# A change to a kernel

A Trainium2 kernel in Tile. Each change is traced through the code before it is run; then its result is given, and at the end why.

## The inputs

From the reference program:

~~~python
D_MODEL = 1024
BATCH = 1
SEQ = 512
DEPTH = 2
N_MIXERS = 2
N_MLA = (DEPTH + 1) // 2
N_HGRN = DEPTH // 2
MLA_HEADS = 8
MLA_Q_LORA = 512
MLA_KV_LORA = 256
MLA_NOPE = 128
MLA_ROPE = 64
MLA_V = 128
ROPE_BASE = 10000.0
ATTN_BLOCK = 128
HGRN_HEADS = 8
HGRN_DK = D_MODEL // HGRN_HEADS
HGRN_DV = D_MODEL // HGRN_HEADS
HGRN_CHUNK = 32
D_FF = 4 * D_MODEL
EPS = 1e-6
DEPTH_2 = 1
HEAD_DIM = 64
DSA_HEADS = 16
DSA_KV_DIM = 64
IDX_HEADS = 8
IDX_DIM = 32
DSA_TOPK = 256
NSA_HEADS = 16
NSA_KV_HEADS = 2
NSA_GROUP = NSA_HEADS // NSA_KV_HEADS
CMP_BLOCK = 32
CMP_STRIDE = 16
SEL_BLOCK = 64
SEL_TOPN = 4
WINDOW = 512
SSD_INNER = 2 * D_MODEL
SSD_HEAD_DIM = 64
SSD_HEADS = SSD_INNER // SSD_HEAD_DIM
SSD_GROUPS = 4
SSD_HPG = SSD_HEADS // SSD_GROUPS
SSD_STATE = 128
SSD_CONV_DIM = SSD_INNER + 2 * SSD_GROUPS * SSD_STATE
CONV_WIDTH = 4
SSD_CHUNK = 128
D_FF_2 = 4 * D_MODEL
Q_BLOCK = 128
NEG = -1e30
D_IN = sum(IN_SPLITS)
_drawn_inputs = setup_inputs
def setup_inputs(seed=0):
    out = dict(first_inputs(seed))
    for name, value in second_inputs(seed + 1).items():
        if name != "x":
            out[name + "_2"] = value
    return out
def setup_inputs(seed=0):
    import zlib
    import numpy as np
    out = dict(_drawn_inputs(seed))
    spreads = {}
    factors = {'hgrn_lb_logits': 8.0,
     'norm1_g_2': 6.174,
     'dsa_q_norm_2': 8.0,
     'dsa_k_norm_2': 8.0,
     'nsa_q_norm_2': 8.0,
     'nsa_k_norm_2': 8.0,
     'nsa_cmp_pos_2': 8.0,
     'ssd_conv_b_2': 8.0,
     'ssd_d_2': 8.0,
     'ssd_norm_g_2': 8.0,
     'norm2_g_2': 4.874}
    for name, (base, spread) in spreads.items():
        noise = np.random.default_rng([zlib.crc32(name.encode()), seed]).standard_normal(out[name].shape)
        drawn = base * np.exp(spread * noise) if base else spread * noise
        out[name] = jnp.asarray(drawn.astype(out[name].dtype))
    for name, factor in factors.items():
        out[name] = (out[name] * factor).astype(out[name].dtype)
    return out
~~~

## The kernel

This version passes the check below. Parts that the changes do not touch are left out, as marked.

~~~python
import math
from contextlib import ExitStack, nullcontext
import numpy as np
import concourse.bass as bass
import concourse.tile as tile
from concourse import mybir
from concourse._compat import with_exitstack
from concourse.masks import make_identity
F32 = mybir.dt.float32
F32R = mybir.dt.float32r
I32 = mybir.dt.int32
U32 = mybir.dt.uint32
# ... lines 13 to 15 left out
PSUM = bass.MemoryType.PSUM
S, D, NT, KD = 512, 1024, 4, 8
DFF = 4096
EPS = 1e-6
NEG = -1e30
# ... lines 21 to 23 left out
def bc_rows(src, n, p=128):
    return bass.AP(tensor=src.tensor, offset=src.offset, ap=[[0, p], [1, n]])
class Kern:
    def __init__(self, tc, ctx, A, out):
        self.tc, self.nc, self.A, self.out = tc, tc.nc, A, out
        self.ctx = ctx
        self.cst = self.pool("cst", 1)
        self.sml = self.pool("sml", 4)
        self.main = ctx.enter_context(ExitStack())
        self.open_main(NB8, NWC)
        self.psum = ctx.enter_context(ExitStack())
# ... lines 35 to 40 stand in the diff
    def pool(self, name, bufs, ctx=None, **kw):
        return (ctx or self.ctx).enter_context(self.tc.tile_pool(name=name, bufs=bufs, reuse_waits="tile", **kw))
    def open_main(self, nb, nw):
        self.main.close()
        self.big = self.pool("big", nb, self.main)
# ... lines 46 to 54 left out
    def soon(self, on):
        return self.tc.high_priority(offset=SOON) if on else nullcontext()
    def four_banks(self):
# ... lines 58 to 60 left out
        return [self.sbank() for _ in range(s)] + [self.obank() for _ in range(o)] + [self.bank() for _ in range(4 - s - o)]
# ... lines 62 to 72 left out
    def sbank(self):
        return self.ss.tile([128, 512], F32, name="psc", tag="ss")
    def tbank(self, dt=F32):
        return self.tp.tile([128, 512], dt, name="pt", tag="tp")
    def consts(self):
        nc, cst = self.nc, self.cst
        self.ident = cst.tile([128, 128], F32, name="ident")
        make_identity(nc, self.ident)
        self.identr = cst.tile([128, 128], F32R, name="identr")
        nc.vector.tensor_copy(self.identr, self.ident)
        self.cm = cst.tile([128, 512], F32, name="cm")
        nc.gpsimd.memset(self.cm, 0.0)
        nc.gpsimd.affine_select(self.cm[:, 384:], self.cm[:, 384:], pattern=[[-1, 128]],
                                compare_op=ALU.is_ge, fill=-NEG, base=0, channel_multiplier=1)
# ... lines 87 to 95 left out
        self.nc.scalar.activation(t, src, AF.Tanh, scale=0.5)
# ... lines 97 to 106 left out
        for _ in range(3):
# ... lines 108 to 118 left out
    def cols_to_parts(self, pool, src, n, dst):
        nc = self.nc
        r = pool.tile([128, 128], F32, name="c2p", tag="c2p", bufs=1)
        nc.sync.dma_start(r[:n], bass.AP(tensor=src.tensor, offset=src.offset, ap=[[128, n], [1, 128]]))
        t = self.tbank()
        nc.tensor.transpose(t[:, :n], r[:n], self.ident[:n, :n])
        nc.vector.tensor_copy(dst, t[:, :n])
# ... lines 126 to 153 left out
    def dense_a(self, W, cols, X, nk, evac, halves=False, fill=False):
        nc = self.nc
        Wv = W.rearrange("(k p) n -> p k n", p=128)
        wr, wc = (self.fwr, self.fwc) if fill else (self.wr, self.wc)
        per = max(1, (1024 if fill else 2048) // (nk * 128))
        i = 0
        wait = []
        while i < len(cols):
            g = 1
            while g < per and i + g < len(cols) and cols[i + g][0] == cols[i + g - 1][0] + 128:
                g += 1
            c0 = cols[i][0]
            last = cols[i + g - 1][1]
            with self.soon(fill):
                r = self.raw(Wv[:, :, c0:c0 + (g - 1) * 128 + last], wr)
            for j in range(g):
                m = cols[i + j][1]
                with self.soon(fill):
                    w = self.chunk(r[:, :, j * 128:j * 128 + m], wc, early=halves and i + j < EA)
                p = self.bank()
                def products(a, b, p=p, w=w, m=m):
                    for k in range(nk):
                        self.mm3(p[:m, a:b], w[:, 0, k], w[:, 1, k], X(k, 0)[:, a:b], X(k, 1)[:, a:b],
                                 k == 0, k == nk - 1)
                def rest(n, p=p, m=m, products=products):
                    products(256, 512)
                    evac(n, p[:m])
                if halves:
                    products(0, 256)
                    wait.append(lambda n=i + j, rest=rest: rest(n))
                    continue
                products(0, 512)
                with self.soon(fill):
                    evac(i + j, p[:m])
            i += g
        if halves:
            self.finish_late()
            for f in wait:
                f()
# ... lines 193 to 226 left out
        for tb in range(NT):
            evac(tb, ps[tb][:, :n])
    def section(self, W, k0, X, nk, evac, bridge=None, pools=(None, None)):
# ... lines 230 to 267 left out
        for _ in self.section(*args, **kw):
# ... lines 269 to 271 left out
        for tb in range(NT):
# ... lines 273 to 277 left out
        for tb in range(NT):
# ... lines 279 to 281 left out
        for tb in range(NT):
# ... lines 283 to 288 left out
        for tb in range(NT):
# ... lines 290 to 312 left out
        for tb in range(NT):
# ... lines 314 to 322 left out
    def add_to(self, acc, first, scale=None):
# ... lines 324 to 332 left out
    def bridge(self, st, acc, g_out, g_in, alloc=None, xn=None):
# ... lines 334 to 342 left out
        sums, xt, todo = {}, [], []
# ... lines 344 to 352 left out
        def half(tb, c):
# ... lines 354 to 380 left out
            if tb == NT - 1:
                while todo:
                    todo.pop(0)()
        def move(tb):
            if not xt:
                xt.extend([(alloc or self.b8)([4, S], F32R, "xT") for _ in range(2)] for _ in range(2))
            self.transposed(xn(tb) if acc is None else acc(tb), KD, lambda k0, k1, hl: xt[hl][k0 // 4], tb)
        return half, move, lambda k, hl: xt[hl][k // 4][:, k % 4]
    def mlp(self, X, w1, w2, g_out, g_next, alloc=None):
        nc = self.nc
        self.banks(4, 2, 0, 2)
        with ExitStack() as st:
            tmp = self.pool("mlpt", 2, st)
            bridge = None
            acc = None
            for s in range(8):
                hT = [self.b8([4, S], F32R, "hT") for _ in range(2)]
                def evac(i, p):
                    r = tmp.tile([128, S], F32, name="r")
                    f = tmp.tile([128, S], F32, name="f")
                    nc.scalar.activation(r, p, AF.Relu)
                    nc.vector.scalar_tensor_tensor(f, p, 0.0, r, op0=ALU.max, op1=ALU.mult)
                    nc.scalar.copy(hT[0][:, i], f)
                    nc.vector.tensor_sub(hT[1][:, i], f, hT[0][:, i])
                self.dense_a(w1, [(s * 512 + i * 128, 128) for i in range(4)], X, KD, evac, halves=(s == 0))
# ... lines 406 to 415 left out
    def softmax(self, pool, score, mask, gate=None):
        nc = self.nc
        out = []
        mn, sm, rc = (self.small(4, n) for n in ("mn", "sm", "rc"))
        for b in range(4):
            W = 128 * (b + 1)
            p = pool.tile([128, W], F32, name=f"p{b}", tag=f"p{b}", bufs=self.pbufs)
            ps = self.sbank()
            score(b, ps[:, :W], W)
            nc.vector.tensor_tensor_reduce(out=p, in0=ps[:, :W], in1=mask(b, W), scale=1.0, scalar=BIG, op0=ALU.add,
# ... lines 426 to 435 stand in the diff
        nc = self.nc
        for kb in range(4):
            W = 512 - 128 * kb
            t = self.tbank()
            for b in range(kb, 4):
                nc.tensor.transpose(t[:, (b - kb) * 128:(b - kb + 1) * 128],
                                    p[b][:, kb * 128:kb * 128 + 128], self.ident)
# ... lines 443 to 446 left out
    def pv2(self, pool, p, v, po, start, stop):
        nc = self.nc
        for kb in range(4):
            W = 512 - 128 * kb
            t = self.tbank()
            for b in range(kb, 4):
                nc.tensor.transpose(t[:, (b - kb) * 128:(b - kb + 1) * 128],
                                    p[b][:, kb * 128:kb * 128 + 128], self.ident)
# ... lines 455 to 459 left out
    def fold(self, po, e, y):
        self.nc.scalar.copy(y[64:], po[64:])
        self.nc.vector.tensor_add(y[64 * e:64 * e + 64], po[:64], y[64:])
    def split_pair(self, h, l, y):
        self.nc.scalar.copy(h, y)
# ... lines 465 to 467 left out
    def rope_tables(self, pool, tmp, positions):
# ... lines 469 to 471 left out
        fr = tmp.tile([128, 32], F32, name="fr", bufs=1)
        for i in range(32):
            nc.gpsimd.memset(fr[:, i:i + 1], float(inv[i]))
        pi = tmp.tile([128, NT, 2], I32, name="pi", bufs=1)
        pos = positions.bitcast(I32) if positions.dtype != I32 else positions
        for tb in range(NT):
# ... lines 478 to 481 left out
        for tb in range(NT):
# ... lines 483 to 513 left out
    def mla(self, X, g_next):
        nc, A = self.nc, self.A
        H = 8
        scale = 192.0 ** -0.5
        self.banks(2, 3, 1, 2)
        with ExitStack() as st:
# ... lines 520 to 523 left out
            win = A["mla_w_in"][0].rearrange("(k p) n -> p k n", p=128)
# ... lines 525 to 620 left out
    def hgrn(self, X, g_next):
        nc, A = self.nc, self.A
        H, C = 8, 32
        self.banks(2, 2, 2, 2)
        with ExitStack() as st:
# ... lines 626 to 628 left out
            win = A["hgrn_w_in"][0]
# ... lines 630 to 654 left out
            nc.gpsimd.affine_select(bdm, bdm, pattern=[[0, 4], [C, 4], [1, C]], compare_op=ALU.is_ge, fill=0.0,
                                    base=0, channel_multiplier=-1)
            am = pl.tile([128, S], F32, name="am")
            nc.gpsimd.memset(am, 0.0)
            ones = pl.tile([128, 1], F32, name="ones")
# ... lines 660 to 691 left out
            cur = inp(0)
# ... lines 693 to 756 left out
        nc.scalar.activation(e, d, AF.Exp, scale=-1.0)
# ... lines 758 to 793 left out
        for tb in range(NT - 1):
# ... lines 795 to 798 left out
        for tb in range(NT):
# ... lines 800 to 810 left out
        for tb in range(NT - 1):
# ... lines 812 to 814 left out
        for tb in (1, 2):
# ... lines 816 to 821 left out
        for tb in range(NT):
# ... lines 823 to 830 left out
        for tb in range(NT):
# ... lines 832 to 837 left out
        for tb in range(NT):
# ... lines 839 to 841 left out
    def bc_row(self, pool, src, n, name):
        t = pool.tile([128, n], F32, name=name, bufs=1)
        self.nc.sync.dma_start(t, bc_rows(src, n))
        return t
# ... lines 846 to 872 left out
    def query_sums(self, pl, p, raw, ss, tb):
        nc = self.nc
        nc.scalar.copy(raw[:, tb], p)
        j = pl.tile([128, 8, 64], F32, name="qj", tag="qj", bufs=1)
        nc.scalar.activation(j, p.rearrange("p (h c) -> p h c", c=64), AF.Square)
        nc.vector.tensor_reduce(ss[:, tb], j, axis=AX.X, op=ALU.add)
    def normed_queries(self, pl, raw, ss, qT):
        nc = self.nc
        r = self.rsqrt(ss.rearrange("p b h -> p (b h)"), 64, 32).rearrange("p (b h) -> p b h", h=8)
        for tb in range(NT):
            q = raw[:, tb].rearrange("p (h c) -> p h c", c=64)
            nc.vector.tensor_mul(q, q, r[:, tb].unsqueeze(2).to_broadcast([128, 8, 64]))
            qs = pl.tile([128, 8, 2, 64], F32R, name="qs", tag="qs", bufs=2)
            nc.scalar.copy(qs[:, :, 0], q)
            nc.vector.tensor_sub(qs[:, :, 1], q, qs[:, :, 0])
            for a in range(2):
                t = self.tbank(F32R)
# ... lines 890 to 892 left out
                nc.scalar.copy(qT[a][:, :, tb * 128:tb * 128 + 128], t.rearrange("p (h c) -> p h c", c=128))
    def queries(self, pl, c0, qT):
        raw = pl.tile([128, NT, 512], F32, name="qraw", tag="qraw", bufs=1)
        ss = pl.tile([128, NT, 8], F32, name="qss", tag="qss", bufs=1)
        self.dense_b(lambda a, b: self.win2[:, a:b, c0:c0 + 512], self.X2, KD, 512,
                     lambda tb, p: self.query_sums(pl, p, raw, ss, tb))
        self.normed_queries(pl, raw, ss, qT)
    def block2(self, X, right, xp):
        nc, A = self.nc, self.A
        self.banks(*BATT)
        self.win = win = A["w_in_2"][0]
        self.win2 = win.rearrange("(k p) n -> p k n", p=128)
        dt = lambda n, name: [self.dram.tile([128, S], F32, name=name, tag=name, bufs=n) for _ in range(n)]
        self.gd, self.zd, self.rd = dt(24, "gd"), dt(16, "zd"), [dt(8, "ra"), dt(8, "rb")]
        with ExitStack() as left:
            self.finish_late()
            self.spill_h()
            self.main.close()
            self.X2 = X
            self.lo = nc.gpsimd
# ... lines 913 to 919 stand in the diff
            self.banks(*BSSD)
            yT, rb = self.ssd(X, win, xp)
            self.banks(4, 2, 0, 2)
            mxp = self.pool("mxp", 4, right, side="right")
# ... lines 924 to 928 left out
        with ExitStack() as st:
# ... lines 930 to 937 left out
    def fill_in(self, base, tiles, silu, dst):
        def evac(i, p):
            o = self.fl.tile([128, S], F32, name="fo", tag="fo")
            if silu:
                self.silu2(o, p, self.fl.tile([128, S], F32, name="fg", tag="fg"))
            else:
                self.nc.scalar.activation(o, p, AF.Tanh, scale=0.5)
            self.nc.sync.dma_start(dst[tiles[i]], o)
        self.dense_a(self.win, [(base + t * 128, 128) for t in tiles], self.X2, KD, evac, fill=True)
# ... lines 947 to 950 left out
    def fill_out(self, br, W, Y, m0=0, m1=8):
        nc = self.nc
        def evac(i, p):
            m = m0 + i
            g = self.fl.tile([128, S], F32, name="fg", tag="fg")
            nc.sync.dma_start(g, self.gd[br * 8 + m])
            o = self.fl.tile([128, S], F32, name="fo", tag="fo")
            nc.vector.scalar_tensor_tensor(o, g, 1.0, p, op0=ALU.add, op1=ALU.mult)
# ... lines 959 to 962 left out
        self.dense_a(W, [(m * 128, 128) for m in range(m0, m1)], Y, KD, evac, fill=True)
    def branch_out(self, W, k0, Y, evac):
        self.dense_a(W[k0 * 128:(k0 + 4) * 128], [(m * 128, 128) for m in range(8)], Y, 4, evac, fill=True)
    def dsa(self, X, win):
        nc, A = self.nc, self.A
        with ExitStack() as st:
            pl = self.pool("dsap", 2, st)
            gk = self.bc_row(pl, A["dsa_k_norm_2"][0], 64, "gk")
            gq = self.bc_row(pl, A["dsa_q_norm_2"][0], 64, "gqd")
# ... lines 972 to 976 left out
            with ExitStack() as st2:
                ip = self.pool("idxp", 1, st2)
                iqT = ip.tile([96, 8, 384], F32R, name="iqT")
                ikT = ip.tile([96, S], F32R, name="ikT")
                iw = ip.tile([128, NT, 8], F32, name="iw")
                kraw = ip.tile([128, 1, NT, 64], F32, name="kraw")
                def evac(tb, p):
                    nc.scalar.copy(kraw[:, 0, tb], p[:, 0:64])
                    self.split_ps(v[:, tb, :64], v[:, tb, 64:], p[:, 64:128])
                    nc.vector.tensor_copy(iw[:, tb], p[:, 416:424])
                    pk = ip.tile([128, 9, 3, 32], F32R, name="ipk")
                    src = p[:, 128:416].rearrange("p (h c) -> p h c", c=32)
                    nc.scalar.copy(pk[:, :, 0], src)
                    nc.vector.tensor_sub(pk[:, 0:8, 1], src[:, 0:8], pk[:, 0:8, 0])
                    nc.scalar.copy(pk[:, 0:8, 2], src[:, 0:8])
                    nc.scalar.copy(pk[:, 8:9, 1], src[:, 8:9])
                    nc.vector.tensor_sub(pk[:, 8:9, 2], src[:, 8:9], pk[:, 8:9, 0])
                    pkf = pk.rearrange("p h a b -> p h (a b)")
                    t = self.tbank(F32R)
                    nc.tensor.transpose(t[:96, :128], pkf[:, 8], self.identr)
                    nc.vector.tensor_copy(ikT[:, tb * 128:tb * 128 + 128], t[:96, :128])
                    if tb:
                        for a in range(2):
                            t = self.tbank(F32R)
                            for i in range(4):
                                nc.tensor.transpose(t[:96, i * 128:i * 128 + 128], pkf[:, a * 4 + i], self.identr)
# ... lines 1003 to 1008 stand in the diff
                    W = 128 * (b + 1)
                    ix = dm[:, OFF[b]:OFF[b] + W]
                    for h in range(8):
                        ps = self.sbank()
                        nc.tensor.matmul(ps[:, :W], iqT[:, h, (b - 1) * 128:b * 128], ikT[:, :W], start=True, stop=True)
                        rl = ip.tile([128, S], F32, name="rl", tag="rl", bufs=2)
                        nc.scalar.activation(rl[:, :W], ps[:, :W], AF.Relu)
                        if h == 0:
                            nc.vector.scalar_tensor_tensor(ix, rl[:, :W], iw[:, b, h:h + 1], self.causal(b, W),
                                                           op0=ALU.mult, op1=ALU.subtract)
                        else:
                            nc.vector.scalar_tensor_tensor(ix, rl[:, :W], iw[:, b, h:h + 1], ix, op0=ALU.mult, op1=ALU.add)
                    m8 = ip.tile([128, 8], F32, name="m8", tag="m8", bufs=2)
                    for _ in range(16):
                        nc.vector.max(m8, ix)
                        nc.vector.match_replace(out=ix, in_to_replace=m8, in_values=ix, imm_value=-BIG)
# ... lines 1025 to 1030 stand in the diff
                self.queries(pl, gi * 512, qT[gi])
            self.fill_gates(0)
            self.fill_gates(1)
            yT = [[self.b8([4, S], F32R, "yT") for _ in range(2)] for _ in range(2)]
            for pr in range(8):
# ... lines 1036 to 1049 left out
    def nsa(self, X, win):
        nc, A = self.nc, self.A
        with ExitStack() as st:
            pl = self.pool("nsap", 1, st)
            gk = pl.tile([128, 3, 64], F32, name="gk3")
            gq = self.bc_row(pl, A["nsa_q_norm_2"][0], 64, "gqn")
            for i in range(3):
                nc.sync.dma_start(gk[:, i], bc_rows(A["nsa_k_norm_2"][0, i], 64))
            nc.vector.tensor_mul(gk, gk, gq[:, None, :].to_broadcast([128, 3, 64]))
# ... lines 1059 to 1063 left out
            t = self.tbank()
            for i in range(2):
                nc.tensor.transpose(t[:, i * 16:i * 16 + 16], posr[:, i], self.ident[:16, :16])
# ... lines 1067 to 1069 left out
            nc.gpsimd.affine_select(vis, vis, pattern=[[128, NT], [-16, 32]], compare_op=ALU.is_ge, fill=-NEG,
                                    base=-31, channel_multiplier=1)
            anyv = pl.tile([128, NT], F32, name="anyv")
            nc.gpsimd.memset(anyv, 1.0)
            nc.gpsimd.affine_select(anyv, anyv, pattern=[[128, NT]], compare_op=ALU.is_ge, fill=0.0,
                                    base=-31, channel_multiplier=1)
# ... lines 1076 to 1087 left out
            nc.gpsimd.memset(keep[:, :, 0:1], 0.0)
            nc.gpsimd.memset(addc[:, :, 0:1], BIG)
            ltm = pl.tile([128, 8, 8], F32, name="ltm")
            nc.gpsimd.memset(ltm, 1.0)
            nc.gpsimd.affine_select(ltm, ltm, pattern=[[1, 8], [-1, 8]], compare_op=ALU.is_gt, fill=0.0,
# ... lines 1093 to 1098 stand in the diff
                yb.append(self.nsa_group(X, g, gk, pos, vis, anyv, keep, addc, ltm, fill))
            self.yT = yb
    def nsa_group(self, X, g, gk, pos, vis, anyv, keep, addc, ltm, fill):
        nc, A = self.nc, self.A
        with ExitStack() as st:
# ... lines 1104 to 1110 left out
            gv = pl.tile([128, NT, 8, 3], F32, name="gates")
            sm = pl.tile([128, 1280], F32, name="slm")
            pcT = [pl.tile([128, 2, S], F32R, name="pcT", bufs=2) for _ in range(2)]
            with ExitStack() as st2:
                ip = self.pool("cmpp", 1, st2)
                kcs = ip.tile([128, 2, S + 8], F32, name="kcs")
                kraw = ip.tile([128, 2, NT, 64], F32, name="kraw")
                def evac(tb, p):
                    c2 = ip.tile([128, 2, 2, 64], F32, name="c2")
                    nc.scalar.copy(c2, p[:, 0:128].rearrange("p (a c) -> p a c", c=64).unsqueeze(2)
                                   .to_broadcast([128, 2, 2, 64]))
                    t = self.tbank()
                    for a in range(2):
                        nc.tensor.transpose(t[:, a * 128:a * 128 + 128], c2[:, a].rearrange("p r c -> p (r c)"),
                                            self.ident)
                    tv = t[:, :256].rearrange("p (a c) -> p a c", c=128)
                    nc.scalar.copy(kcs[0:64, :, tb * 128 + 1:tb * 128 + 129], tv[0:64])
                    nc.vector.tensor_copy(kcs[64:128, :, tb * 128:tb * 128 + 128], tv[64:128])
                    kv = p[:, 128:384].rearrange("p (e i c) -> p e i c", i=2, c=64)
                    nc.scalar.copy(kraw[:, :, tb], kv[:, :, 0])
                    self.split_ps(vv[:, tb, :, :64], vv[:, tb, :, 64:], kv[:, :, 1])
                    nc.scalar.activation(gv[:, tb], p[:, 384:408].rearrange("p (h r) -> p h r", r=3), AF.Tanh, scale=0.5)
                    nc.vector.tensor_scalar(gv[:, tb], gv[:, tb], 0.5, 0.5, op0=ALU.mult, op1=ALU.add)
# ... lines 1134 to 1136 left out
                self.dense_b(wsrc, X, KD, 408, evac)
                self.normed_keys(ip, kraw, 2, NT, lambda i: gk[:, 1 + i], lambda i: kS[i][:, 0], lambda i: kL[i][:, 0])
                for i in range(2):
# ... lines 1140 to 1148 left out
                    p = self.sbank()
                    for k in range(16):
                        self.mm3(p[:32, :64], bs[:, 0, k], bs[:, 1, k], w[:, 0, k], w[:, 1, k], k == 0, k == 15)
                    if i == 0:
                        self.normed_keys(ip, p[:32, None, None, :64], 1, 1, lambda i: gk[:, 0], lambda i: kc[:, 0],
                                         lambda i: kcl[:, 0])
                    else:
                        vc = ip.tile([32, 128], F32R, name="vc")
                        self.split_ps(vc[:, :64], vc[:, 64:], p[:32, :64])
                        for a in range(4):
                            nc.scalar.copy(vc4[32 * a:32 * a + 32], vc)
            qT = [self.b8([4, S], F32R, "qT") for _ in range(2)]
            with ExitStack() as st2:
                ip = self.pool("cmpa", 1, st2)
                self.queries(ip, 1448 + g * 512, qT)
                pc = ip.tile([128, NT, 8, 32], F32, name="pc")
                imp = ip.tile([128, NT, 8], F32, name="imp")
                b8n = lambda x: x.unsqueeze(2).to_broadcast([128, 8, 32])
                for tb in range(NT):
                    ps = self.sbank()
# ... lines 1169 to 1174 left out
                    pcv = pc[:, tb]
                    nc.vector.tensor_tensor(pcv, ps[:, :256].rearrange("p (h n) -> p h n", n=32),
                                            vis[:, tb, None, :].to_broadcast([128, 8, 32]), op=ALU.add)
# ... lines 1178 to 1180 left out
                    nc.scalar.activation(pcv, pcv, AF.Exp, scale=-1.0)
                    s8 = self.small(8, "s8")
                    nc.vector.tensor_reduce(s8, pcv, axis=AX.X, op=ALU.add)
                    nc.vector.reciprocal(s8, s8)
                    nc.vector.tensor_scalar(s8, s8, anyv[:, tb:tb + 1], None, op0=ALU.mult)
                    nc.vector.tensor_mul(pcv, pcv, b8n(s8))
                    pn = self.small(32, "pn")
                    nc.vector.tensor_reduce(pn, pcv.rearrange("p h n -> p n h"), axis=AX.X, op=ALU.add)
                    nc.vector.tensor_reduce(imp[:, tb], pn.rearrange("p (j n) -> p j n", n=4), axis=AX.X, op=ALU.add)
                    nc.vector.tensor_add(imp[:, tb, 1:], imp[:, tb, 1:], pn[:, 3:28:4])
# ... lines 1191 to 1198 stand in the diff
                nc.vector.tensor_tensor(eq, ii, jj, op=ALU.is_equal)
                nc.vector.tensor_mul(eq, eq, ltm[:, None].to_broadcast([128, NT, 8, 8]))
                nc.vector.tensor_add(gt, gt, eq)
                nc.vector.tensor_reduce(imp, gt, axis=AX.X, op=ALU.add)
                nc.vector.tensor_scalar(imp, imp, 3.5, -NEG, op0=ALU.is_gt, op1=ALU.mult)
                for b in range(NT):
                    W = 128 * (b + 1)
                    nb = W // 64
                    nc.vector.tensor_tensor(sm[:, OFF[b]:OFF[b] + W].rearrange("p (j c) -> p j c", c=64),
                                            self.causal(b, W).rearrange("p (j c) -> p j c", c=64),
                                            imp[:, b, :nb].unsqueeze(2).to_broadcast([128, nb, 64]), op=ALU.add)
                for half in range(2):
                    t = self.tbank()
                    for tb in range(NT):
                        nc.tensor.transpose(t[:, tb * 128:tb * 128 + 128],
                                            pc[:, tb, half * 4:half * 4 + 4].rearrange("p h n -> p (h n)"), self.ident)
                    self.split_ps(pcT[half][:, 0], pcT[half][:, 1], t)
            fill()
            pl = self.pool("nsat", 2, st)
            yT = [self.b8([4, S], F32R, "yT") for _ in range(2)]
            for pr in range(4):
                y = pl.tile([128, S], F32, name="y", tag="y", bufs=1)
                for e in range(2):
# ... lines 1222 to 1227 left out
                    for br in range(2):
# ... lines 1229 to 1231 left out
                            nc.tensor.matmul(ps, q[:64, qq], kL[br][:, 0, :W], start=False, stop=True)
                        mask = self.causal if br else (lambda b, W: sm[:, OFF[b]:OFF[b] + W])
                        p = self.softmax(pl, score, mask, gate=gv[:, :, i, br + 1])
                        self.pv2(pl, p, lambda kb: vv[:, kb, br], po, False, br == 1)
# ... lines 1236 to 1241 stand in the diff
            pl = self.pool("ssdp", 1, st)
# ... lines 1243 to 1307 stand in the diff
                    nc.vector.scalar_tensor_tensor(c[:, s:], p[:, :S - s], cw[:, 3 - s, m:m + 1], c[:, s:],
                                                   op0=ALU.mult, op1=ALU.add)
                t = ta("ct")
                nc.scalar.activation(t, c, AF.Tanh)
                EN(nc, CE).scalar_tensor_tensor(c, t, 1.0, c, op0=ALU.add, op1=ALU.mult)
# ... lines 1313 to 1315 left out
            def prep(g):
                bmT, cmT, bmt = tr("bmT", "bm", 2), tr("cmT", "bc", 8), tr("bmt", "bc", 8)
                cbm = ta("cbm", "cbm", 2)
                b = []
                def evac_b(_, p):
                    c = conv(16 + g, p, ta("cv", "cv", 2))
                    self.split_ps(bmT[0], bmT[1], c)
                    b.append(c)
                def second():
                    t = self.tbank()
                    for tb in range(NT):
                        nc.tensor.transpose(t[:, tb * 128:tb * 128 + 128], b[0][:, tb * 128:tb * 128 + 128], self.ident)
                    self.split_ps(bmt[0], bmt[1], t)
                    self.dense_a(win, [(5336 + (20 + g) * 128, 128)], X, KD,
                                 lambda _, p: self.split_ps(cmT[0], cmT[1], conv(20 + g, p, ta("cv", "cv", 2))), fill=True)
                def masked():
                    pb = self.sbank()
# ... lines 1333 to 1335 left out
                    nc.vector.tensor_mul(cbm.rearrange("p (c i) -> p c i", i=128), pb.rearrange("p (c i) -> p c i", i=128),
                                         tri[:, None, :].to_broadcast([128, NT, 128]))
                bc[g] = (cmT, bmt, cbm)
                return [lambda: self.dense_a(win, [(5336 + (16 + g) * 128, 128)], X, KD, evac_b, fill=True), second, masked]
            xz = {}
            def inputs(m):
# ... lines 1342 to 1345 left out
                return [lambda i=i: self.dense_a(win, [(5336 + (m + i) * 128, 128)], X, KD,
                                                 lambda _, p: conv(m + i, p, xz[m + i][0]), fill=True) for i in range(2)]
            conv_in = {}
# ... lines 1349 to 1356 left out
            def split_y(m, y):
# ... lines 1358 to 1360 left out
                nc.scalar.activation(hi, y, AF.Copy, scale=gn[:, m:m + 1])
                nc.vector.scalar_tensor_tensor(lo, y, gn[:, m:m + 1], hi, op0=ALU.mult, op1=ALU.subtract)
# ... lines 1363 to 1365 left out
                else:
                    split_y(m, y)
            def pair(m):
                return self.ssd_pair(ta, tr, m, *xz[m], *bc[m // 4], dsk, dt, acum, dtd, cd, ssq, done)
# ... lines 1370 to 1376 stand in the diff
                    conv_in[m], conv_in[m + 1] = inputs(m + 2)
                if r == PR and g < 4:
                    preps[m], preps[m + 1], late = prep(g)
# ... lines 1380 to 1398 stand in the diff
                nc.sync.dma_start(y, yd[i])
                split_y(8 + i, y)
            pq = self.tbank()[:, :NT]
            for c in range(NT):
                nc.tensor.matmul(pq[:, c:c + 1], ssq[:, c * 128:c * 128 + 128], ones[:, :1], start=True, stop=True)
            r = self.rsqrt(pq, 2048, 4, 4 * EPS)
            t = self.tbank()
            for tb in range(NT):
                nc.tensor.transpose(t[:, tb * 128:tb * 128 + 128], r[:, tb:tb + 1].to_broadcast([128, 128]), self.ident)
            rb = self.fl.tile([128, S], F32, name="rb", tag="rb", bufs=1)
            nc.vector.tensor_copy(rb, t)
        return yT, rb
    def ssd_out(self, yT, rb, mxp):
        nc = self.nc
        mx = [[mxp.tile([128, 4, S], F32R, name="mxs", bufs=4) for _ in range(2)] for _ in range(2)]
        def evac(i, p):
            g = self.fl.tile([128, S], F32, name="fg", tag="fg")
            r = self.fl.tile([128, S], F32, name="fo", tag="fo")
            nc.sync.dma_start(g, self.gd[16 + i])
            nc.sync.dma_start(r, self.rd[1][i])
            nc.vector.scalar_tensor_tensor(g, g, 1.0, p, op0=ALU.add, op1=ALU.mult)
# ... lines 1420 to 1433 left out
    def ssd_pair(self, ta, tr, m, xs, zs, cmT, bmt, cbm, dsk, dt, acum, dtd, cd, ssq, done):
# ... lines 1435 to 1437 left out
        bh = lambda x, n: x[:, :n, 2 * m:2 * m + 2].unsqueeze(3).to_broadcast([128, n, 2, 64])
        v = lambda x: x.rearrange("p (c h d) -> p c h d", h=2, d=64)
        t = self.tbank()
# ... lines 1441 to 1471 left out
        st = ta("st")
        nc.scalar.copy(st[:, C[0]], pu[:, C[0]])
        for c in (1, 2):
            for e in range(2):
                f = slice(c * 128 + e * 64, c * 128 + e * 64 + 64)
                b = slice(c * 128 - 128 + e * 64, c * 128 - 64 + e * 64)
                nc.vector.scalar_tensor_tensor(st[:, f], st[:, b], cd[:, c, 2 * m + e:2 * m + e + 1], pu[:, f],
                                               op0=ALU.mult, op1=ALU.add)
# ... lines 1480 to 1482 left out
        y = ta("y")
        for e in range(2):
            Lh, Ll = Ls[e]
            r = slice(64 * e, 64 * e + 64)
            py = self.sbank()
# ... lines 1488 to 1490 left out
            nc.vector.scalar_tensor_tensor(y[r], xs[r], dsk[r, m:m + 1], py[:64], op0=ALU.mult, op1=ALU.add)
        po = self.sbank()
# ... lines 1493 to 1511 left out
EN = lambda nc, i: (nc.vector, nc.gpsimd)[i]
BP = 1
HT = 0
CE = 0
# ... lines 1516 to 1521 stand in the diff
DPB = 2
DTB = 2
NTB = 2
BSSD = 2, 3, 0, 3
# ... lines 1526 to 1529 left out
def build(tc, A, out, stages=ALL_STAGES):
    with ExitStack() as ctx:
# ... lines 1532 to 1537 left out
        right = ctx.enter_context(ExitStack())
        xp = None
        def alloc(st):
            nonlocal xp
# ... lines 1542 to 1545 left out
        X = k.norm_in(gains[stages[0]], alloc(stages[0]))
        for i, st in enumerate(stages):
            nxt = stages[i + 1] if i + 1 < len(stages) else None
            g = gains[nxt] if nxt else None
            if st == "mla":
                X = k.mla(X, g)
            elif st.startswith("mlp"):
                j = int(st[3:])
                X = k.mlp(X, A["mlp_w1"][j], A["mlp_w2"][j], ng[j, 3], g, alloc(nxt))
            elif st == "hgrn":
                X = k.hgrn(X, g)
            elif st == "b2":
# ... lines 1558 to 1581 left out
~~~

## The check

Each version is built for the chip and then run in the instruction-level simulator with its race detector on. The run must end, and the outputs must be finite and agree with the reference within bounds. A version can fail by a data race, a semaphore race, a deadlock, NaN or inf, wrong values, a read of memory that it has not written, or a refusal by the build. The simulator fills memory that was never written with NaN and refuses most reads of bytes that still belong to an earlier tile. Tile gives a tile its slot at its first write; tiles of one tag take their slots in the order in which the code first writes them, while other ready work may be reordered; a deadlock over slots is found when the kernel is built.

## Change 1, to the kernel above

~~~diff
--- before.py
+++ after.py
@@ -35,6 +35,7 @@
         self.banks(4, 2, 0, 2)
         self.lo = self.nc.vector
         self.late = []
+        self.pn = ()
         self.pbufs, self.tbufs = PBUFS, TBUFS
         self.dram = self.pool("dram", NT, space=bass.MemoryType.DRAM)
         self.consts()
@@ -426,10 +427,11 @@
                                            op1=ALU.min, accum_out=mn[:, b:b + 1])
             nc.scalar.activation(p, p, AF.Exp, bias=mn[:, b:b + 1], scale=-1.0, accum_out=sm[:, b:b + 1])
             nc.vector.reciprocal(rc[:, b:b + 1], sm[:, b:b + 1])
+            eng = nc.gpsimd if b in self.pn else nc.vector
             if gate is not None:
-                nc.vector.tensor_scalar(p, p, rc[:, b:b + 1], gate[:, b:b + 1], op0=ALU.mult, op1=ALU.mult)
+                eng.tensor_scalar(p, p, rc[:, b:b + 1], gate[:, b:b + 1], op0=ALU.mult, op1=ALU.mult)
             else:
-                nc.vector.tensor_scalar(p, p, rc[:, b:b + 1], None, op0=ALU.mult)
+                eng.tensor_scalar(p, p, rc[:, b:b + 1], None, op0=ALU.mult)
             out.append(p)
         return out
     def pv(self, pool, p, v, po, start, stop):
@@ -913,7 +915,9 @@
             self.big = self.pool("b2", 6, left)
             self.fl = self.pool("fill", 2, left)
             self.fwr, self.fwc = self.pool("fwr", 2, left), self.pool("fwc", 2, left)
+            sc = self.pool("sc", 1, left)
             with ExitStack() as att:
+                self.ssd_consts(sc, att)
                 self.wr, self.wc = self.pool("awr", 2, att), self.pool("awc", 2, att)
                 self.dsa(X, win)
                 self.nsa(X, win)
@@ -1003,6 +1007,7 @@
                             nc.scalar.copy(iqT[:, a * 4:a * 4 + 4, (tb - 1) * 128:tb * 128],
                                            t[:96].rearrange("p (h c) -> p h c", c=128))
                 self.dense_b(lambda a, b: self.win2[:, a:b, 1024:1448], X, KD, 424, evac)
+                self.late_sums()
                 self.normed_keys(ip, kraw, 1, NT, lambda i: gk, lambda i: kh[:, 0], lambda i: kl[:, 0])
                 nc.vector.tensor_copy(dm[:, :128], self.causal(0, 128))
                 for b in range(1, 4):
@@ -1025,6 +1030,7 @@
                     nc.vector.tensor_scalar(ix, ix, -2e38, -NEG, op0=ALU.is_gt, op1=ALU.mult)
             pl = self.pool("dsat", 2, st)
             self.pbufs, self.tbufs = DPB, DTB
+            self.pn = DPN
             qT = []
             for gi in range(2):
                 qT.append([self.b8([4, S], F32R, "qT") for _ in range(2)])
@@ -1093,6 +1099,7 @@
                                     base=0, channel_multiplier=0)
             ya, yb = self.yT, []
             self.pbufs, self.tbufs = NPB, NTB
+            self.pn = NPN
             for g in range(2):
                 fill = [lambda: (self.fill_out(0, A["w_br_dsa_2"][0], lambda k, hl: ya[k // 4][hl][:, k % 4])),
                         lambda: self.fill_z(0, 16)][g]
@@ -1191,8 +1198,8 @@
                     nc.vector.tensor_mul(pcv, pcv, gv[:, tb, :, 0:1].to_broadcast([128, 8, 32]))
                 nc.vector.tensor_mul(imp, imp, keep)
                 nc.vector.tensor_add(imp, imp, addc)
-                gt = ip.tile([128, NT, 8, 8], F32, name="gtm")
-                eq = ip.tile([128, NT, 8, 8], F32, name="eqm")
+                ge = ip.tile([128, 2, NT, 8, 8], F32, name="gtm", tag="qj", bufs=1)
+                gt, eq = ge[:, 0], ge[:, 1]
                 ii = imp.unsqueeze(2).to_broadcast([128, NT, 8, 8])
                 jj = imp.unsqueeze(3).to_broadcast([128, NT, 8, 8])
                 nc.vector.tensor_tensor(gt, ii, jj, op=ALU.is_gt)
@@ -1236,6 +1243,78 @@
                     self.fold(po, e, y)
                 self.split_pair(yT[0][:, pr], yT[1][:, pr], y)
             return yT
+    def ssd_consts(self, pl, st):
+        nc, A = self.nc, self.A
+        tmp = self.pool("sctmp", 1, st)
+        cw = pl.tile([128, 5, 24], F32, name="cwT")
+        for w in range(4):
+            self.cols_to_parts(tmp, A["ssd_conv_w_2"][0, w], 24, cw[:, w])
+        self.cols_to_parts(tmp, A["ssd_conv_b_2"][0], 24, cw[:, 4])
+        gn = pl.tile([128, 16], F32, name="gn")
+        self.cols_to_parts(tmp, A["ssd_norm_g_2"][0], 16, gn)
+        dsk = pl.tile([128, 16], F32, name="dsk")
+        d = A["ssd_d_2"][0]
+        for e in range(2):
+            nc.sync.dma_start(dsk[64 * e:64 * e + 64],
+                              bass.AP(tensor=d.tensor, offset=d.offset + e, ap=[[0, 64], [2, 16]]))
+        dtb = self.bc_row(pl, A["ssd_dt_bias_2"][0], 32, "dtb")
+        na = self.bc_row(pl, A["ssd_a_log_2"][0], 32, "na")
+        nc.scalar.activation(na, na, AF.Exp)
+        nc.vector.tensor_scalar(na, na, -1.0, None, op0=ALU.mult)
+        tri = pl.tile([128, 128], F32, name="tri")
+        nc.gpsimd.memset(tri, 1.0)
+        nc.gpsimd.affine_select(tri, tri, pattern=[[1, 128]], compare_op=ALU.is_ge, fill=0.0, base=0,
+                                channel_multiplier=-1)
+        ones = pl.tile([128, 128], F32, name="ones2")
+        nc.gpsimd.memset(ones, 1.0)
+        cwf = cw.rearrange("p a b -> p (a b)")
+        nc.vector.tensor_scalar(cwf, cwf, 0.5, None, op0=ALU.mult)
+        self.sc = cw, gn, dsk, tri, ones, *self.time_steps(pl, tri, ones, dtb, na)
+    def time_steps(self, pl, tri, ones, dtb, na):
+        nc = self.nc
+        dt, acum, dtd, cd = (pl.tile([128, NT, 32], F32, name=n) for n in ("dt", "acum", "dtd", "cd"))
+        todo = []
+        def evac_dt(_, p):
+            x = self.fl.tile([128, S], F32, name="fo", tag="fo")[:32]
+            nc.scalar.copy(x, p)
+            t = self.tbank()
+            for tb in range(NT):
+                nc.tensor.transpose(t[:, tb * 32:tb * 32 + 32], x[:, tb * 128:tb * 128 + 128], self.ident[:32, :32])
+            q = self.fl.tile([128, S], F32, name="fg", tag="fg")
+            m, e, s, r = (q[:, n * 128:n * 128 + 128] for n in range(4))
+            x = self.fl.tile([128, S], F32, name="fo", tag="fo")
+            da = x[:, 128:256]
+            x = x[:, :128]
+            nc.vector.tensor_tensor(x.rearrange("p (c h) -> p c h", h=32), t[:, :128].rearrange("p (c h) -> p c h", h=32),
+                                    dtb[:, None, :].to_broadcast([128, NT, 32]), op=ALU.add)
+            nc.vector.tensor_scalar(m, x, 0.0, None, op0=ALU.max)
+            nc.scalar.activation(e, x, AF.Abs)
+            nc.scalar.activation(e, e, AF.Exp, scale=-1.0)
+            nc.vector.tensor_scalar(s, e, 2.0, None, op0=ALU.add)
+            nc.vector.reciprocal(s, s)
+            nc.vector.tensor_mul(s, s, e)
+            nc.vector.tensor_mul(e, s, s)
+            nc.vector.tensor_scalar(r, e, 1.0 / 17, None, op0=ALU.mult)
+            for n in (15, 13, 11, 9, 7, 5, 3):
+                nc.vector.scalar_tensor_tensor(r, r, 1.0 / n, e, op0=ALU.add, op1=ALU.mult)
+            nc.vector.scalar_tensor_tensor(r, r, 1.0, s, op0=ALU.add, op1=ALU.mult)
+            dtf = dt.rearrange("p c h -> p (c h)")
+            nc.vector.scalar_tensor_tensor(dtf, r, 2.0, m, op0=ALU.mult, op1=ALU.add)
+            nc.vector.tensor_mul(da.rearrange("p (c h) -> p c h", h=32), dt, na[:, None, :].to_broadcast([128, NT, 32]))
+            todo.append(lambda: sums(da))
+        def sums(da):
+            pc = self.sbank()
+            nc.tensor.matmul(pc[:, :128], tri, da, start=True, stop=True)
+            nc.tensor.matmul(pc[:, 128:256], ones, da, start=True, stop=True)
+            fl = lambda x: x.rearrange("p c h -> p (c h)")
+            nc.vector.tensor_copy(fl(acum), pc[:, :128])
+            nc.vector.tensor_tensor(fl(dtd), pc[:, 128:256], fl(acum), op=ALU.subtract)
+            nc.scalar.activation(fl(dtd), fl(dtd), AF.Exp)
+            nc.vector.tensor_mul(fl(dtd), fl(dtd), fl(dt))
+            nc.scalar.activation(fl(cd), pc[:, 128:256], AF.Exp)
+        self.dense_a(self.win, [(8408, 32)], self.X2, KD, evac_dt, fill=True)
+        self.late_sums = todo[0]
+        return dt, acum, dtd, cd
     def ssd(self, X, win, xp):
         nc, A = self.nc, self.A
         with ExitStack() as st:
@@ -1243,65 +1322,7 @@
             ta = lambda name, tag="ta", bufs=NTA: pl.tile([128, S], F32, name=name, tag=tag, bufs=bufs)
             tr = lambda name, tag="tr", bufs=NTR, n=S: [pl.tile([128, n], F32R, name=name, tag=tag, bufs=bufs) for _ in range(2)]
             xt8 = lambda shape, dt, name: xp.tile([128] + shape, dt, name=name, tag="b8")
-            cw = pl.tile([128, 5, 24], F32, name="cwT")
-            for w in range(4):
-                self.cols_to_parts(pl, A["ssd_conv_w_2"][0, w], 24, cw[:, w])
-            self.cols_to_parts(pl, A["ssd_conv_b_2"][0], 24, cw[:, 4])
-            gn = pl.tile([128, 16], F32, name="gn")
-            self.cols_to_parts(pl, A["ssd_norm_g_2"][0], 16, gn)
-            dsk = pl.tile([128, 16], F32, name="dsk")
-            d = A["ssd_d_2"][0]
-            for e in range(2):
-                nc.sync.dma_start(dsk[64 * e:64 * e + 64],
-                                  bass.AP(tensor=d.tensor, offset=d.offset + e, ap=[[0, 64], [2, 16]]))
-            dtb = self.bc_row(pl, A["ssd_dt_bias_2"][0], 32, "dtb")
-            na = self.bc_row(pl, A["ssd_a_log_2"][0], 32, "na")
-            nc.scalar.activation(na, na, AF.Exp)
-            nc.vector.tensor_scalar(na, na, -1.0, None, op0=ALU.mult)
-            tri = pl.tile([128, 128], F32, name="tri")
-            nc.gpsimd.memset(tri, 1.0)
-            nc.gpsimd.affine_select(tri, tri, pattern=[[1, 128]], compare_op=ALU.is_ge, fill=0.0, base=0,
-                                    channel_multiplier=-1)
-            ones = pl.tile([128, 128], F32, name="ones2")
-            nc.gpsimd.memset(ones, 1.0)
-            dt, acum, dtd, cd = (pl.tile([128, NT, 32], F32, name=n) for n in ("dt", "acum", "dtd", "cd"))
-            def evac_dt(_, p):
-                x = ta("dtx")
-                nc.scalar.copy(x[:32], p)
-                t = self.tbank()
-                for tb in range(NT):
-                    nc.tensor.transpose(t[:, tb * 32:tb * 32 + 32], x[:32, tb * 128:tb * 128 + 128], self.ident[:32, :32])
-                x = ta("dtx")[:, :128]
-                m, e, s, r = (ta(n)[:, :128] for n in ("sm_", "se_", "ss_", "sr_"))
-                nc.vector.tensor_tensor(x.rearrange("p (c h) -> p c h", h=32), t[:, :128].rearrange("p (c h) -> p c h", h=32),
-                                        dtb[:, None, :].to_broadcast([128, NT, 32]), op=ALU.add)
-                nc.vector.tensor_scalar(m, x, 0.0, None, op0=ALU.max)
-                nc.scalar.activation(e, x, AF.Abs)
-                nc.scalar.activation(e, e, AF.Exp, scale=-1.0)
-                nc.vector.tensor_scalar(s, e, 2.0, None, op0=ALU.add)
-                nc.vector.reciprocal(s, s)
-                nc.vector.tensor_mul(s, s, e)
-                nc.vector.tensor_mul(e, s, s)
-                nc.vector.tensor_scalar(r, e, 1.0 / 17, None, op0=ALU.mult)
-                for n in (15, 13, 11, 9, 7, 5, 3):
-                    nc.vector.scalar_tensor_tensor(r, r, 1.0 / n, e, op0=ALU.add, op1=ALU.mult)
-                nc.vector.scalar_tensor_tensor(r, r, 1.0, s, op0=ALU.add, op1=ALU.mult)
-                dtf = dt.rearrange("p c h -> p (c h)")
-                nc.vector.scalar_tensor_tensor(dtf, r, 2.0, m, op0=ALU.mult, op1=ALU.add)
-                da = ta("da")[:, :128]
-                nc.vector.tensor_mul(da.rearrange("p (c h) -> p c h", h=32), dt, na[:, None, :].to_broadcast([128, NT, 32]))
-                pc = self.sbank()
-                nc.tensor.matmul(pc[:, :128], tri, da, start=True, stop=True)
-                nc.tensor.matmul(pc[:, 128:256], ones, da, start=True, stop=True)
-                fl = lambda x: x.rearrange("p c h -> p (c h)")
-                nc.vector.tensor_copy(fl(acum), pc[:, :128])
-                nc.vector.tensor_tensor(fl(dtd), pc[:, 128:256], fl(acum), op=ALU.subtract)
-                nc.scalar.activation(fl(dtd), fl(dtd), AF.Exp)
-                nc.vector.tensor_mul(fl(dtd), fl(dtd), fl(dt))
-                nc.scalar.activation(fl(cd), pc[:, 128:256], AF.Exp)
-            self.dense_a(win, [(8408, 32)], X, KD, evac_dt, fill=True)
-            cwf = cw.rearrange("p a b -> p (a b)")
-            nc.vector.tensor_scalar(cwf, cwf, 0.5, None, op0=ALU.mult)
+            cw, gn, dsk, tri, ones, dt, acum, dtd, cd = self.sc
             def conv(m, p, c):
                 nc.scalar.activation(c, p, AF.Identity, bias=cw[:, 4, m:m + 1], scale=cw[:, 3, m:m + 1])
                 for s in (1, 2, 3):
@@ -1370,7 +1391,7 @@
             cur = pair(0)
             next(cur)
             gates = list(range(8))
-            preps = {}
+            preps, after = {}, None
             for m in range(16):
                 g, r = m // 4 + 1, m % 4
                 if m % 2 == 0 and m + 2 < 16:
@@ -1380,19 +1401,27 @@
                 gate = lambda: self.fill_gates(2, gates[0], gates.pop(0) + 1)
                 if r == 3 and g < 4:
                     late()
-                if m + 1 < 16:
-                    after = pair(m + 1)
-                    next(after)
-                if m in conv_in:
-                    conv_in[m]()
-                elif gates:
-                    gate()
-                next(cur)
-                if m in preps:
-                    preps[m]()
-                elif m in GD and gates:
-                    gate()
-                next(cur, None)
+                def d1():
+                    if m in conv_in:
+                        conv_in[m]()
+                    elif gates:
+                        gate()
+                def d2():
+                    if m in preps:
+                        preps[m]()
+                    elif m in GD and gates:
+                        gate()
+                def s1():
+                    nonlocal after
+                    if m + 1 < 16:
+                        after = pair(m + 1)
+                        next(after)
+                def s2():
+                    next(cur)
+                def s4():
+                    next(cur, None)
+                for f in ORD:
+                    (d1, d2, s1, s2, s4)[f]()
                 cur = after
             for i in range(4):
                 y = ta("y")
@@ -1516,6 +1545,9 @@
 LP = 1
 GD = 2, 3, 6, 7, 10, 11, 12, 13
 PR = 0
+DPN = 0, 1
+NPN = 1, 2
+ORD = 3, 2, 0, 1, 4
 NT3 = 6
 PBUFS = 2
 NPB = 2
~~~

### Trace

1. Hunks in order.
 - `__init__`: adds `self.pn = ()`.
 - `softmax`: the final `tensor_scalar` on the SBUF tile `p` moves to GpSimd for `b in self.pn`.
 - `block2`: adds pool `sc` (bufs 1) in `left`; `ssd_consts(sc, att)` runs before `dsa`.
 - `dsa`: calls `self.late_sums()` after `dense_b`, and sets `self.pn = DPN`.
 - `nsa`: sets `self.pn = NPN`.
 - `nsa_group`: `gt` and `eq` become halves of one tile `ge` with tag `qj`, bufs 1.
 - `ssd_consts` and `time_steps` are new; they use `sctmp`, tags `fo` and `fg` of `fill`, `tbank`, `sbank` and `bank`.
 - `ssd`: the setup is removed and `self.sc` is unpacked.
 - `ssd` loop: the five parts run in the order `ORD = 3, 2, 0, 1, 4`.
 - Constants `DPN`, `NPN` and `ORD` are added.

2. GpSimd in `softmax`. Is an operand in PSUM? `p` comes from `pool.tile`, `rc` from `self.small`, and `gate` is a view of `gv`, a tile of an SBUF pool. The scores stay in `ps`, which only the VectorE `tensor_tensor_reduce` reads. The PSUM ban of the Trainium skill ("PSUM") is therefore not touched. Writer to reader: ACT writes `p` and `sm`, VectorE writes `rc`, GpSimd rewrites `p` in place, and `pv`/`pv2` transposes it. Each handoff is a declared tile access, so semaphores are generated. In and out are the same bytes, and every Q7 core handles its own partitions, so the rule about a different core's partitions is not met. The scalars were written by VectorE, not by Pool. With DPN, b=0 and 1 go to Pool; with NPN, b=1 and 2. MLA runs with `()`. This closes.

3. Names before use in `ssd_consts`. It reads `self.fl`, `self.fwr`, `self.fwc`, `self.win` and `self.X2`. The first three are made just above it, and `self.X2 = X` stands earlier in `block2`. `dense_a(..., fill=True)` picks `(self.fwr, self.fwc)`, so the `awr` pools opened afterwards are not needed. The banks are those of `self.banks(*BATT)`. Attention already uses `sbank` and `tbank` under it, and `fill_gates` belongs to that phase too.

4. Does `late_sums` exist when it is set? `dense_a` with `halves=False` calls `evac(i + j, p[:m])` at once, and `evac_dt` appends to `todo`. One column block (8408, 32) gives one call, so `todo[0]` exists. It is assigned before `time_steps` returns, and the call in `dsa` follows. The starred tuple on the right side is legal Python. Finding: defined in time.

5. Slots of `fo` and `fg` in `evac_dt`. `fl` has 2 buffers. `fo` #1 is `x[:32]`, written by ACT and read by four transposes with `ident[:32, :32]`. `fg` #1 is `q`, split at columns 0, 128, 256 and 384 into `m, e, s, r`. `fo` #2 holds `x` in 0:128 and `da` in 128:256; `da` is sliced before `x` is rebound, so its offset is right. Are unwritten bytes read? `m` is written from `x`, `e` by Abs, `s` from `e`, `r` from `e`, and `da` by the multiply over all 128 columns (4×32). The matmuls read only `da`. Every column read has a writer.

6. `fo` #2 lives until `late_sums`. Could another `fo` wait on it in a cycle? Between the two, the printed code has `bc_row`s, pool tiles and `dense_b`, whose `evac` takes `ip` tiles. The first fills come after, at `self.fill_gates(0)`. Lines 972 to 976 are left out. Even one `fo` there would get slot #1, free after the transposes. No cycle is visible.

7. `sums`: `pc` takes 128 columns from `tri` and 128 from `ones`, both `start=True`. Per the Trainium skill ("PSUM"), `first_mm` clears bits and not data, and neither group accumulates again, so columns 0:128 keep their sums. `dtd = exp(total − acum)·dt` and `cd = exp(total)` are unchanged. `dt` was written in `evac_dt`. In the code the banks of `dense_b` are evacuated before `pc`, since `evac(tb, ps[tb][:, :n])` runs inside `dense_b`.

8. Do the parameters keep their values? `cw` gets rows 0..4 of 24 columns, then the 0.5 factor is applied once; the old factor line is removed. `na` is exp then −1, before `time_steps`. `gn`, `dsk`, `tri` and `ones` are copied unchanged. The unpack order `cw, gn, dsk, tri, ones, dt, acum, dtd, cd` matches the build order. `sc` sits in `left`, outside `att`, so it outlives attention and is open in `ssd`. `sctmp` closes with `att`. The stack nesting holds: sc, sctmp, awr, awc, then the pools of `dsa`/`nsa`.

9. Space. `sc` adds 480+64+64+128+128+512+512+4·512 = 3936 bytes per partition before padding, and `c2p` 512 more during attention. `ssdp` loses the same constants. `cmpa` loses 2048 bytes by the `qj` sharing. The attention total cannot be formed, since several tiles and constants are left out. This stays a risk of a refusal.

10. `ge` on tag `qj`. `qj` is [128, 8, 64] = 2048 bytes; `ge` is 2·4·8·8·4 = 2048 bytes. Both are in pool `ip` (`cmpa`), because `self.queries(ip, ...)` passes it through. The last `qj` read is the fourth `tensor_reduce` into `ss`, whose result leads to `qT` and then the scores feeding `imp`. `ge` is first written after those. `gt` and `eq` are each written in full before being read. This closes.

11. Loop order. `(d1, d2, s1, s2, s4)` under 3,2,0,1,4 gives s2, s1, d1, d2, s4; it was s1, d1, s2, d2, s4.
 - m=0: s2 resumes `cur`, already advanced by the `next(cur)` before the loop; s1 starts pair 1; d1 is the conv of x[2]; d2 is `preps[0]`; s4 ends pair 0.
 - m=1: pair 2 starts, with its conv done in d1 of m=0. d1 makes x[3], d2 runs `second`.
 - m=3: `late()` runs before the parts, so `bc[1]` is complete when pair 4 starts.
 - m=15: s1 does nothing, s2 and s4 finish pair 15.
 Each generator still gets three advances in its own order. `nonlocal after` binds to the `after` set in `ssd` by `preps, after = {}, None`. The closures run in the same trip, so `m`, `cur` and `gates` are current.

12. Can the new order deadlock slots? Between trips only the first part of pair m+1 is live, as before. s2 now runs with less live than before. s1 now runs beside the stage-2 leftovers of `cur` (before, beside its stage-1 ones). d1 runs beside stage-2 leftovers and the new pair's first stage, the same load d2 already bore, and d2's `prep` convs take no fewer tiles. The one new combination is s1's inner peak on top of stage-2 leftovers. `NTA`, `NTR` and the yields are left out, so this is not fully closed. Rewrites of x inputs do not change: xz[m+2] is still written in d1 of trip m.

13. Weighing. No certain fault was found. The remaining risks are SBUF space in attention, then a slot cycle in `ssd_pair` from the moved s1. The riskiest new access is the late read of `da` in `fo` #2; it closes on step 6: `fo` #2 lives until `late_sums`, and another `fo` would get slot #1, free after the transposes. The forecast is that the version builds and gives the same values.

Verdict before the run: it passes the check (chance of passing: 77 in 100).

### Result

The version passed the check.

## Why change 1 passed

A near version was refused by the build:

~~~text
AssertionError: tensor_tensor partition size mismatch: AP[0] has 32 partitions, AP[1] has 128 partitions
  line 1272, in ssd_consts: self.sc = cw, gn, dsk, tri, ones, *self.time_steps(pl, tmp, tri, ones, dtb, na)
  line 1311, in time_steps: self.dense_a(self.win, [(8408, 32)], self.X2, KD, evac_dt, fill=True)
  line 188, in dense_a: evac(i + j, p[:m])
  line 1285, in evac_dt: nc.vector.tensor_tensor(x.rearrange("p (c h) -> p c h", h=32), t[:, :128].rearrange("p (c h) -> p c h", h=32),
~~~

From that version to this one (the hunks that bear on the fault; 4 others are left out):

~~~diff
--- before.py
+++ after.py
@@ -1199,6 +1199,6 @@
                 nc.vector.tensor_mul(imp, imp, keep)
                 nc.vector.tensor_add(imp, imp, addc)
-                gt = ip.tile([128, NT, 8, 8], F32, name="gtm")
-                eq = ip.tile([128, NT, 8, 8], F32, name="eqm")
+                ge = ip.tile([128, 2, NT, 8, 8], F32, name="gtm", tag="qj", bufs=1)
+                gt, eq = ge[:, 0], ge[:, 1]
                 ii = imp.unsqueeze(2).to_broadcast([128, NT, 8, 8])
                 jj = imp.unsqueeze(3).to_broadcast([128, NT, 8, 8])
@@ -1270,17 +1270,20 @@
         cwf = cw.rearrange("p a b -> p (a b)")
         nc.vector.tensor_scalar(cwf, cwf, 0.5, None, op0=ALU.mult)
-        self.sc = cw, gn, dsk, tri, ones, *self.time_steps(pl, tmp, tri, ones, dtb, na)
-    def time_steps(self, pl, tmp, tri, ones, dtb, na):
-        nc = self.nc
-        ta = lambda name: tmp.tile([128, 128], F32, name=name)
+        self.sc = cw, gn, dsk, tri, ones, *self.time_steps(pl, tri, ones, dtb, na)
+    def time_steps(self, pl, tri, ones, dtb, na):
+        nc = self.nc
         dt, acum, dtd, cd = (pl.tile([128, NT, 32], F32, name=n) for n in ("dt", "acum", "dtd", "cd"))
+        todo = []
         def evac_dt(_, p):
-            x = tmp.tile([32, S], F32, name="dtr")
+            x = self.fl.tile([128, S], F32, name="fo", tag="fo")[:32]
             nc.scalar.copy(x, p)
             t = self.tbank()
             for tb in range(NT):
                 nc.tensor.transpose(t[:, tb * 32:tb * 32 + 32], x[:, tb * 128:tb * 128 + 128], self.ident[:32, :32])
-            x = tmp.tile([32, S], F32, name="dtr")
-            m, e, s, r = (ta(n) for n in ("sm_", "se_", "ss_", "sr_"))
+            q = self.fl.tile([128, S], F32, name="fg", tag="fg")
+            m, e, s, r = (q[:, n * 128:n * 128 + 128] for n in range(4))
+            x = self.fl.tile([128, S], F32, name="fo", tag="fo")
+            da = x[:, 128:256]
+            x = x[:, :128]
             nc.vector.tensor_tensor(x.rearrange("p (c h) -> p c h", h=32), t[:, :128].rearrange("p (c h) -> p c h", h=32),
                                     dtb[:, None, :].to_broadcast([128, NT, 32]), op=ALU.add)
~~~

The easiest place to break was the second `x` in `evac_dt`. Four transposes turn `x[:, tb * 128:tb * 128 + 128]`, 32 partitions by 128 columns, into `t[:, tb * 32:tb * 32 + 32]`, 128 partitions by 32 columns. The add that follows therefore needs a 128-partition output. The passing version has it: `x = self.fl.tile([128, S], F32, name="fo", tag="fo")`, then `x = x[:, :128]`; `[:32]` is kept only on the first `fo`, which holds the untransposed rows.

The near version made the second tile with `tmp.tile([32, S], F32, name="dtr")`. The build stopped at that add: "AP[0] has 32 partitions, AP[1] has 128 partitions". The deciding rule, equal partition counts in `tensor_tensor`, comes from the message. By the shapes its 512 columns would also give 16 groups of 32 against 4, which the message does not name. In the code before the change, `ta("dtx")[:, :128]` gave all 128 partitions.

Of the near diff's other differences, the printed ones include the shared `ge` and the `todo` list, and four hunks are left out. The build stopped at the add, so that run tests neither `ge` nor the use of `todo`. The late read of `da` holds because `fo` #2 lives until `late_sums`; `self.late_sums()` also stands before `self.fill_gates(0)`, the first fill printed after it.

On a chip. No chip run of this version is shown, and a pass in the simulator leaves that open.

The trace in hindsight. The forecast was right. The number in step 9 holds: its terms, 480+64+64+128+128+512+512+4·512, add up to 3936 bytes. Step 5 came closest to the deciding place: it followed `fo` #2 and the split at "columns 0, 128, 256 and 384", but checked columns and writers, not the 128 partitions on which the near version failed. Recounted: `sc` takes 3936 bytes per partition before padding; `qj` and `ge` take 2048 each; the new order is s2, s1, d1, d2, s4. The pass settles, for build and simulator, the doubts of step 9 on space, of step 12 on slots in `ssd_pair`, and of step 6 on `fo`. Steps 6, 9 and 12 rested partly on left-out lines, and step 2 took the pool of `gv` to be SBUF without its printed definition.

To carry over. When scratch tiles are re-homed around a transpose, recheck the partition count as well as the columns of each tile used after it; the input had 32 partitions here and the result has 128.
